# A change to a kernel

A Trainium2 kernel in Tile for eight cores. Each change is traced through the code before it is run; then its result is given, and at the end why.

## The inputs

From the reference program:

~~~python
D_MODEL = 1024
BATCH = 1
SEQ = 1024
DEPTH = 1
D_MIX = D_MODEL
D_HGRN = D_MIX // 2
D_CONV = D_MIX - D_HGRN
HGRN_HEAD_DIM = 128
HGRN_HEADS = D_HGRN // HGRN_HEAD_DIM
CHUNK = 64
CONV_WIDTH = 31
CONV_PAD = CONV_WIDTH // 2
N_IN = 5 * D_HGRN + 2 * D_CONV
PEER_HEADS = 8
PEER_KEYS = 128
PEER_EXPERTS = PEER_KEYS * PEER_KEYS
PEER_TOPK = 16
PEER_DKEY = 256
PEER_HALF = PEER_DKEY // 2
PEER_BLOCK = 128
EPS = 1e-6
kernel_name = 'hgrn2_conformer_peer_hybrid_encoder'
_drawn_inputs = setup_float32
def setup_float32(seed: int = 0) -> dict:
    key = jax.random.key(0)
    ks = jax.random.split(key, 24)
    nrm = jax.random.normal
    f32 = jnp.float32
    Dm = D_MODEL
    return {
        'x': nrm(ks[0], (BATCH, SEQ, Dm), f32),
        'c': nrm(ks[1], (BATCH, Dm), f32),
        'ada_w': nrm(ks[2], (DEPTH, Dm, 6 * Dm), f32) * (0.5 * Dm ** -0.5),
        'ada_b': nrm(ks[3], (DEPTH, 6 * Dm), f32) * 0.02,
        'norm_mix_g': 1.0 + 0.05 * nrm(ks[4], (DEPTH, Dm), f32),
        'w_in': nrm(ks[5], (DEPTH, Dm, N_IN), f32) * Dm ** -0.5,
        'lb_gamma_fwd': 0.1 * nrm(ks[6], (DEPTH + 1, D_HGRN), f32),
        'lb_gamma_bwd': 0.1 * nrm(ks[7], (DEPTH + 1, D_HGRN), f32),
        'hgrn_norm_g': 1.0 + 0.05 * nrm(ks[8], (DEPTH, D_HGRN), f32),
        'conv_w': nrm(ks[9], (DEPTH, CONV_WIDTH, D_CONV), f32) * CONV_WIDTH ** -0.5,
        'conv_b': 0.02 * nrm(ks[10], (DEPTH, D_CONV), f32),
        'conv_ln_g': 1.0 + 0.05 * nrm(ks[11], (DEPTH, D_CONV), f32),
        'conv_ln_b': 0.02 * nrm(ks[12], (DEPTH, D_CONV), f32),
        'w_out': nrm(ks[13], (DEPTH, D_MIX, Dm), f32) * D_MIX ** -0.5,
        'norm_ffn_g': 1.0 + 0.05 * nrm(ks[14], (DEPTH, Dm), f32),
        'peer_wq': nrm(ks[15], (DEPTH, Dm, PEER_HEADS * PEER_DKEY), f32) * Dm ** -0.5,
        'peer_keys1': nrm(ks[16], (DEPTH, PEER_KEYS, PEER_HALF), f32) * PEER_HALF ** -0.5,
        'peer_keys2': nrm(ks[17], (DEPTH, PEER_KEYS, PEER_HALF), f32) * PEER_HALF ** -0.5,
        'peer_u': nrm(ks[18], (DEPTH, PEER_EXPERTS, Dm), f32) * Dm ** -0.5,
        'peer_v': nrm(ks[19], (DEPTH, PEER_EXPERTS, Dm), f32),
        'final_ada_w': nrm(ks[20], (Dm, 2 * Dm), f32) * (0.5 * Dm ** -0.5),
        'final_ada_b': 0.02 * nrm(ks[21], (2 * Dm,), f32),
        'final_norm_g': 1.0 + 0.05 * nrm(ks[22], (Dm,), f32),
    }
def setup_float32(seed=0):
    import zlib
    import numpy as np
    out = dict(_drawn_inputs(seed))
    spreads = {}
    factors = {'norm_mix_g': 2.798,
     'lb_gamma_fwd': 8.0,
     'lb_gamma_bwd': 8.0,
     'hgrn_norm_g': 3.813,
     'conv_b': 16.163,
     'conv_ln_g': 11.946,
     'conv_ln_b': 29.683,
     'norm_ffn_g': 3.073}
    for name, (base, spread) in spreads.items():
        noise = np.random.default_rng([zlib.crc32(name.encode()), seed]).standard_normal(out[name].shape)
        drawn = base * np.exp(spread * noise) if base else spread * noise
        out[name] = __import__('jax').numpy.asarray(drawn.astype(out[name].dtype))
    for name, factor in factors.items():
        out[name] = (out[name] * factor).astype(out[name].dtype)
    return out
def setup_inputs():
    return {k: jnp.asarray(v).astype(jnp.bfloat16) for k, v in setup_float32(0).items()}
~~~

## The kernel

This version passes the check below. Parts that the changes do not touch are left out, as marked.

~~~python
import numpy as np
import concourse.bass as bass
import concourse.tile as tile
from concourse import mybir
from concourse.kernels.custom_comms.mesh import tile_mesh_einops_device
F32 = mybir.dt.float32
BF = mybir.dt.bfloat16
I32 = mybir.dt.int32
ALU = mybir.AluOpType
ACT = mybir.ActivationFunctionType
AX = mybir.AxisListType
ALL = ("core_a", "core_b", "hbm")
RG = [list(range(8))]
# ... lines 14 to 26 left out
def kernel(tc, ins, outs):
# ... lines 28 to 52 left out
    sel_d = nc.inline_tensor(sel_np, "sel_c")
    cm_d = nc.inline_tensor(cm_np, "cmask_c")
# ... lines 55 to 57 left out
    wq = ins["peer_wq"][0]
# ... lines 59 to 61 left out
    es = ExitStack()
    with es:
        persist = es.enter_context(tc.sbuf_pool(name="persist", bufs=1))
        psA = es.enter_context(tc.psum_pool(name="psA", bufs=1))
        psT = es.enter_context(tc.psum_pool(name="psT", bufs=2))
        def pa(name):
# ... lines 68 to 73 stand in the diff
        sel = persist.tile([128, 8, 128], BF, name="sel")
        ones = persist.tile([128, 128], BF, name="ones")
        nc.vector.memset(ones[:], 1.0)
        epsb = persist.tile([128, 1], F32, name="epsb")
# ... lines 78 to 81 left out
        h2h = persist.tile([128, 1024], BF, name="h2h")
        h2l = persist.tile([128, 1024], BF, name="h2l")
        g2bc = persist.tile([128, 1024], BF, name="g2bc")
        gfbc = persist.tile([128, 1024], BF, name="gfbc")
        fshbc = persist.tile([128, 1024], BF, name="fshbc")
# ... lines 87 to 92 stand in the diff
        def rsqrt(dst, src):
            n, w = src.shape
            nc.gpsimd.tensor_scalar(dst, src, EPS, None, ALU.add)
            nc.gpsimd.tensor_tensor(dst, dst, mhalf[0:n, 0:w], ALU.pow)
        def rsqrt_act(dst, src):
            n = src.shape[0]
            nc.scalar.activation(dst, src, ACT.Ln, bias=epsb[0:n])
            nc.scalar.activation(dst, dst, ACT.Exp, scale=-0.5)
# ... lines 101 to 104 left out
        veca = fp.tile([8, 128], BF, name="veca")
        vecb = fp.tile([12, 128], BF, name="vecb")
# ... lines 107 to 115 stand in the diff
            nc.sync.dma_start(out=adaw[:, a * 4:(a + 1) * 4, :],
                              in_=ada_w[a * 512:(a + 1) * 512, :].rearrange("(k p) c -> p k c", p=128))
        nc.sync.dma_start(out=fadaw[:], in_=fada_w.rearrange("(k p) c -> p k c", p=128))
        for a in range(4):
            nc.sync.dma_start(out=xs[:, 2 * a:2 * a + 2, :], in_=xv[:, 2 * a:2 * a + 2, :])
        wh = fp.tile([128, 3, 8, 128], BF, name="wh", tag="wh")
        for j, off in ((1, pid * 128 + 512), (0, head * 128), (2, head * 128 + 1536)):
            nc.sync.dma_start(out=wh[:, j, :, :], in_=w_in[:, bass.ds(off, 128)].rearrange("(k p) c -> p k c", p=128))
        xo = fp.tile([128, 1024], BF, name="xo")
        nc.sync.dma_start(out=xo[:], in_=x[bass.ds(pid * 128, 128), :])
        xh = fp.tile([32, 1024], BF, name="xh")
        nc.sync.dma_start(out=xh[0:16, :], in_=x[bass.ds((pid * 128 + 1008) % 1024, 16), :])
        nc.sync.dma_start(out=xh[16:32, :], in_=x[bass.ds((pid * 128 + 128) % 1024, 16), :])
        nc.gpsimd.affine_select(out=ident[:], in_=ones[:], pattern=[[-1, 128]], compare_op=ALU.is_equal, fill=0.0,
                                base=0, channel_multiplier=1)
# ... lines 131 to 135 left out
        nc.gpsimd.dma_start(out=cw[:], in_=ins["conv_w"][0].rearrange("w (k p) -> (w k) p", p=128))
        vload(nc.gpsimd, vecb, 0, ins["norm_mix_g"][0], 8)
# ... lines 138 to 145 stand in the diff
        nc.scalar.activation(csig[:], colc[:], ACT.Sigmoid)
        cact = fp.tile([128, 8], BF, name="cact")
# ... lines 148 to 150 left out
        ps = pa("mv")
        for j in range(6):
            for k in range(8):
                nc.tensor.matmul(ps[:, j:j + 1], lhsT=adaw[:, k, j * 128:(j + 1) * 128], rhs=cact[:, k:k + 1],
                                 start=(k == 0), stop=(k == 7))
        for j in range(2):
# ... lines 157 to 163 stand in the diff
        gath = persist.tile([128, 8, 8], F32, name="gath")
# ... lines 165 to 175 stand in the diff
        for i in range(8):
            nc.scalar.activation(junk[:], xs[:, i, :], ACT.Square, scale=1.0 / 32, accum_out=ssx[:, i:i + 1])
        def xscale(i):
            rsqrt(rsx[:, i:i + 1], ssx[:, i:i + 1])
            nc.vector.tensor_scalar(xs[:, i, :], xs[:, i, :], rsx[:, i:i + 1], None, ALU.mult)
        xscale(0)
        for i in range(8):
            if i < 7:
                xscale(i + 1)
            tp = pt("tpx")
            for k in range(8):
                nc.tensor.transpose(tp[:, k * 128:(k + 1) * 128], xs[:, i, k * 128:(k + 1) * 128], perm[:])
            eng = nc.scalar.copy if i >= 6 else nc.vector.tensor_copy
# ... lines 189 to 215 stand in the diff
        nc.vector.tensor_sub(lbd[:, 0:1], col[:, 8:9], col[:, 9:10])
        nc.vector.tensor_sub(lbd[:, 1:2], col[:, 10:11], col[:, 11:12])
        nc.vector.tensor_sub(lbd[:, 2:3], lbd[:, 1:2], lbd[:, 0:1])
        nc.vector.scalar_tensor_tensor(lbd[:, 3:4], lbd[:, 2:3], flags[:, 0:1], lbd[:, 0:1], ALU.mult, ALU.add)
# ... lines 220 to 232 left out
        wzq = fp.tile([128, 2, 8, 128], BF, name="wzq", tag="bb")
        wv = fp.tile([128, 8, 128], BF, name="wv", tag="e4")
        for k in range(8):
            if k % 2:
# ... lines 237 to 243 stand in the diff
        wc = wgc[:, :, 512:1536]
        un0 = persist.tile([128, 4, 1024], BF, name="un0", tag="ws")
        nc.sync.dma_start(out=un0[:], in_=ins["peer_u"][0][0:512, :].rearrange("(c p) d -> p c d", p=128))
        bz = fp.tile([128, 4], F32, name="bz")
        bv = fp.tile([128, 128], F32, name="bv")
        ps = pa("pb1")
# ... lines 250 to 261 left out
        vv = fp.tile([128, 8, 128], BF, name="vv", tag="r4")
        kf = fp.tile([128, 1024], BF, name="kf", tag="r5")
        logf = fp.tile([128, 1024], F32, name="logf", tag="h2")
        HS = [slice(0, 512), slice(512, 1024)]
        for hf in range(2):
# ... lines 267 to 272 left out
        for hf in range(2):
            nc.scalar.activation(logf[:, HS[hf]], sg[:, HS[hf]], ACT.Ln, scale=omlb[:], bias=lb[:])
        nc.scalar.preload_act_table_set("exp_and_others")
        bb = fp.tile([128, 1024], F32, name="bb", tag="bb2")
        for hf in range(2):
            ps = pa("pq")
            for k in range(8):
                nc.tensor.matmul(ps[:], lhsT=wzq[:, 0, k, :], rhs=xT[:, k, HS[hf]], start=(k == 0), stop=(k == 7))
            nc.scalar.activation(qz[:, HS[hf]], ps[:], ACT.Tanh, scale=0.5, bias=bz[:, 2:3])
            nc.vector.tensor_tensor_scan(bb[:, HS[hf]], smask[:], logf[:, HS[hf]], 0.0, ALU.mult, ALU.add)
            nc.vector.tensor_scalar(qz[:, HS[hf]], qz[:, HS[hf]], 0.5, 0.5, ALU.mult, ALU.add)
# ... lines 284 to 289 stand in the diff
                for k in range(8):
                    nc.tensor.matmul(ps[:, i * 128:(i + 1) * 128],
                                     lhsT=xT[:, k, (hf * 4 + i) * 128:(hf * 4 + i + 1) * 128],
# ... lines 293 to 305 stand in the diff
            for k in range(8):
                nc.tensor.transpose(tp[:, k * 128:(k + 1) * 128], xn[:, k * 128:(k + 1) * 128], ident[:])
            xn = fp2.tile([128, 1024], BF, name="xn")
            nc.vector.tensor_scalar(xn[0:32, :], xh[:], sso[0:32, 3:4], None, ALU.mult)
            th = pt("tph")
# ... lines 311 to 321 left out
        e1 = fp.tile([128, 1024], BF, name="e1")
        e2 = fp.tile([128, 1024], BF, name="e2")
        e3 = fp.tile([128, 1024], BF, name="e3")
# ... lines 325 to 327 left out
        qr, kr, qe, ku = e1, e2, e3, e4
        an = fp.tile([128, 16], F32, name="an")
# ... lines 330 to 345 stand in the diff
            nc.vector.tensor_tensor(bm[:, N, :], b3[:, N, :], b3[:, N, 31:32].broadcast_to([128, 8, 64]), ALU.subtract)
            nc.scalar.activation(e4[:, H], blf[:, H], ACT.Exp)
            nc.scalar.activation(an[:, N], b3[:, N, 63], ACT.Exp)
            nc.scalar.activation(e1[:, H], bmf[:, H], ACT.Exp)
            nc.scalar.activation(e2[:, H], bmf[:, H], ACT.Exp, scale=-1.0)
            nc.scalar.activation(e3[:, H], bb[:, H], ACT.Exp)
            nc.vector.tensor_mul(ku[:, H], kf[:, H], e4[:, H])
# ... lines 353 to 369 stand in the diff
            nc.gpsimd.tensor_copy(zz[:, 2, N, 32:64], qr3[:, N, 32:64])
# ... lines 371 to 392 stand in the diff
                nc.tensor.matmul(ps[:, i * 128:(i + 1) * 128], lhsT=kr1,
                                 rhs=qr[:, t * 128:(t + 1) * 128], start=True, stop=False)
                nc.tensor.matmul(ps[:, i * 128:(i + 1) * 128], lhsT=kr2, rhs=qr2, start=False, stop=True)
# ... lines 396 to 408 stand in the diff
                (nc.vector.tensor_copy if i % 2 else nc.scalar.copy)(
                    osend[:, bass.ds(dirn * (7 - 2 * t) + t, 1), :].rearrange("p a t -> p (a t)"), ps[:, i * 128:(i + 1) * 128])
        sgate = fp.tile([128, 4, 128], F32, name="sgate")
# ... lines 412 to 418 stand in the diff
                for k in range(8):
                    nc.tensor.matmul(ps[:, m * 128:(m + 1) * 128], lhsT=wg[:, k, m * 128:(m + 1) * 128],
                                     rhs=hoT[:, k, 16:144], start=(k == 0), stop=(k == 7))
            nc.scalar.activation(gs[:], ps[:].rearrange("p (m t) -> p m t", m=4), ACT.Tanh, scale=0.5)
            nc.vector.tensor_scalar(gs[:], gs[:], 0.5, 0.5, ALU.mult, ALU.add)
# ... lines 424 to 426 left out
        def conv_in(m):
            pz = pa("pca")
            for k in range(8):
                nc.tensor.matmul(pz[:, 160:320], lhsT=wc[:, k, 512 + m * 128:512 + (m + 1) * 128],
                                 rhs=hoT[:, k, :], start=(k == 0), stop=(k == 7))
            for k in range(8):
                nc.tensor.matmul(pz[:, 0:160], lhsT=wc[:, k, m * 128:(m + 1) * 128],
                                 rhs=hoT[:, k, :], start=(k == 0), stop=(k == 7))
            csg = fp2.tile([128, 160], F32, name="csg")
            nc.scalar.activation(csg[:], pz[:, 160:320], ACT.Tanh, scale=0.5)
            nc.vector.tensor_scalar(csg[:], csg[:], 0.5, 0.5, ALU.mult, ALU.add)
            nc.vector.tensor_tensor(hc[:, m, :], pz[:, 0:160], csg[:], ALU.mult)
            nc.vector.tensor_scalar(hc[:, m, 0:16], hc[:, m, 0:16], flags[:, 1:2], None, ALU.mult)
            nc.vector.tensor_scalar(hc[:, m, 144:160], hc[:, m, 144:160], flags[:, 2:3], None, ALU.mult)
        def conv(m):
            pc = pa("pcv")
            for w in range(31):
                nc.tensor.matmul(pc[:, 0:128], lhsT=dgs[m // 2][:, m % 2, w, :], rhs=hc[:, m, w + 1:w + 129],
# ... lines 445 to 518 stand in the diff
                for kk in range(4):
                    dg = fp2.tile([128, 128], BF, name="dg")
                    nc.vector.tensor_scalar(dg[:], ident[:], src[:, hf * 4 + kk:hf * 4 + kk + 1], None, ALU.mult)
                    nc.tensor.matmul(ps[:, kk * 128:(kk + 1) * 128], lhsT=ones[:], rhs=dg[:], start=True, stop=True)
                nc.scalar.copy(dst[:, hf * 512:(hf + 1) * 512], ps[:])
        g1bc = fp.tile([128, 1024], BF, name="g1bc", tag="e4")
        spread(g1bc, modC[:, 16:24])
# ... lines 526 to 549 stand in the diff
        nc.vector.tensor_scalar(hnb[:], h2[:], ss2[:, 3:4], None, ALU.mult)
        tp = pt("th2")
        for k in range(8):
            nc.tensor.transpose(tp[:, k * 128:(k + 1) * 128], hnb[:, k * 128:(k + 1) * 128], ident[:])
        for k in range(8):
            tk = tp[:, k * 128:(k + 1) * 128].rearrange("p (h t) -> p h t", h=2)
            if k % 2:
# ... lines 557 to 566 stand in the diff
            for j in range(4):
                m = m4 * 4 + j
                for k in range(8):
                    nc.tensor.matmul(ps[:, j * 128:(j + 1) * 128], lhsT=wqt[m // 8][:, k, (m % 8) * 128:(m % 8 + 1) * 128],
                                     rhs=hn2T[:, :, k, :], start=(k == 0), stop=(k == 7))
# ... lines 572 to 577 left out
                                 rhs=keysT[:, m % 2, :], start=True, stop=True)
# ... lines 579 to 584 stand in the diff
        spread(gfbc, gfc)
        spread(fshbc, modC[:, 48:56])
# ... lines 587 to 602 stand in the diff
            tmp = pp2.tile([128, 128], F32, name="tmp")
# ... lines 604 to 659 left out
        tp = pt("tsl")
        for j in range(3):
            nc.tensor.transpose(tp[:, j * 128:(j + 1) * 128], slots[:, j, :, :].rearrange("p h j -> p (h j)"), ident[:])
        slT = pp.tile([128, 3, 128], BF, name="slT")
        nc.vector.tensor_copy(slT[:], tp[:, 0:384].rearrange("p (j t) -> p j t", j=3))
# ... lines 665 to 670 stand in the diff
            if sub == 0:
                wsends.append((pp if ch % 2 == 0 else persist).tile([128, 8, 16, 32], BF, name="wsend", tag="ws"))
            wsend = wsends[ch]
            tt0 = ch * 32 + sub * 16
            def bc16(j):
                return slT[:, j, tt0:tt0 + 16].unsqueeze(1).broadcast_to([128, 128, 16])
            oa = pp2.tile([128, 128, 16], BF, name="oa")
            ob = pp2.tile([128, 128, 16], BF, name="ob")
# ... lines 679 to 681 left out
            for t4i in range(4):
                ps = pa("pw")
                for j in range(4):
                    t = t4i * 4 + j
                    nc.tensor.matmul(ps[:, j * 128:(j + 1) * 128], lhsT=ob[:, :, t], rhs=oa[:, :, t], start=True, stop=True)
                t0 = sub * 16 + t4i * 4
# ... lines 688 to 751 stand in the diff
~~~

## The check

Each version is built for the chip and then run in the instruction-level simulator with its race detector on. The run must end, and the outputs must be finite and agree with the reference within bounds. A version can fail by a data race, a semaphore race, a deadlock, NaN or inf, wrong values, a read of memory that it has not written, or a refusal by the build. The simulator fills memory that was never written with NaN and refuses most reads of bytes that still belong to an earlier tile. Tile gives a tile its slot at its first write; tiles of one tag take their slots in the order in which the code first writes them, while other ready work may be reordered; a deadlock over slots is found when the kernel is built. The race detector takes semaphore waits and drains, with what follows from them, as order. Queue order serves between TensorE's matmuls and transposes, except in the row-tile case below; on another engine it does not order a compute instruction's write after an earlier compute instruction's read, whatever the distance. It also counts as data races, when nothing orders them, two engines on one PSUM bank and 32-partition quadrant, reads included; two matmuls from different row tiles of one tiling mode into one bank and quadrant; and two Pool instructions in which different Q7 cores both read or both write the same 16 partitions, the cores being counted from each operand's start partition. A wait on an engine's compute instruction covers its earlier compute instructions. Most reads of SBUF or PSUM bytes last written under another tensor's name are refused, padding included.

## Change 1, to the kernel above

~~~diff
--- before.py
+++ after.py
@@ -68,6 +68,9 @@
             return psA.tile([128, 512], F32, tag="a", name=name, bufs=4)
         def pt(name):
             return psT.tile([128, 1024], BF, tag="t", name=name)
+        def pf2(name):
+            return psA.tile([128, 2048], BF, tag="f", name=name, bufs=1)
+        POOL, PE, DVE, SCA = (mybir.EngineType.Pool, mybir.EngineType.PE, mybir.EngineType.DVE, mybir.EngineType.Activation)
         ident = persist.tile([128, 128], BF, name="ident")
         flags = persist.tile([128, 4], F32, name="flags")
         cmask = persist.tile([128, 128], I32, name="cmask")
@@ -87,6 +90,7 @@
         hn2T = persist.tile([128, 2, 8, 64], BF, name="hn2T")
         iotai = persist.tile([128, 128], I32, name="iotai")
         keysT = persist.tile([128, 2, 128], BF, name="keysT")
+        pool_order = es.enter_context(tc.manual_schedule(engines={POOL}))
         front = ExitStack()
         fp = front.enter_context(tc.sbuf_pool(name="front", bufs=1))
         fp2 = front.enter_context(tc.sbuf_pool(name="front2", bufs=2))
@@ -107,9 +111,9 @@
         vec2 = fp.tile([32, 128], BF, name="vec2")
         def vload(eng, tl, row, ap, n):
             eng.dma_start(out=tl[row:row + n, :], in_=ap.rearrange("(k p) -> k p", p=128))
-        adaw = fp.tile([128, 8, 768], BF, name="adaw", tag="w16", bufs=3)
+        adaw = persist.tile([128, 8, 768], BF, name="adaw", tag="w16", bufs=3)
         fadaw = fp.tile([128, 8, 256], BF, name="fadaw", tag="h3")
-        xs = fp.tile([128, 8, 1024], BF, name="xs", tag="w16", bufs=3)
+        xs = persist.tile([128, 8, 1024], BF, name="xs", tag="w16", bufs=3)
         xv = x.rearrange("(i p) d -> p i d", p=128)
         vload(nc.sync, vecc, 0, ins["c"][0], 8)
         for a in range(2):
@@ -138,8 +142,17 @@
         nc.gpsimd.dma_start(out=vecb[8:10, :], in_=ins["lb_gamma_fwd"][:, bass.ds(head * 128, 128)])
         nc.gpsimd.dma_start(out=vecb[10:12, :], in_=ins["lb_gamma_bwd"][:, bass.ds(head * 128, 128)])
         nc.gpsimd.dma_start(out=flags[:], in_=flags_d[bass.ds(pid, 1), :, :].rearrange("a p f -> (a p) f"))
+        for row, ap, n in ((0, ins["norm_ffn_g"][0], 8), (8, ins["final_norm_g"], 8), (16, ins["hgrn_norm_g"][0], 4),
+                           (20, ins["conv_b"][0], 4), (24, ins["conv_ln_g"][0], 4), (28, ins["conv_ln_b"][0], 4)):
+            vload(nc.gpsimd, vec2, row, ap, n)
+        nc.gpsimd.dma_start(out=cmask[:], in_=cm_d[:, :])
+        keys = fp.tile([128, 2, 128], BF, name="keys")
+        nc.gpsimd.dma_start(out=keys[:, 0, :], in_=ins["peer_keys1"][0])
+        nc.gpsimd.dma_start(out=keys[:, 1, :], in_=ins["peer_keys2"][0])
+        nc.gpsimd.iota(iotai[:], [[1, 128]], base=0, channel_multiplier=0)
+        nc.gpsimd.dma_start(out=sel[:], in_=sel_d[:, :, :])
         colc = fp.tile([128, 8], F32, name="colc")
-        tp = pt("tpv")
+        tp = pf2("tpv")
         nc.tensor.transpose(tp[:, 0:8], vecc[:], ident[0:8, 0:8])
         nc.vector.tensor_copy(colc[:], tp[:, 0:8])
         csig = fp.tile([128, 8], F32, name="csig")
@@ -157,7 +170,7 @@
             for k in range(8):
                 nc.tensor.matmul(ps[:, 6 + j:7 + j], lhsT=fadaw[:, k, j * 128:(j + 1) * 128], rhs=cact[:, k:k + 1],
                                  start=(k == 0), stop=(k == 7))
-        tp = pt("tpa")
+        tp = pf2("tpa")
         nc.tensor.transpose(tp[:, 0:8], veca[:], ident[0:8, 0:8])
         nc.vector.tensor_copy(cola[:], tp[:, 0:8])
         nc.vector.tensor_add(pay[:], ps[:, 0:8], cola[:])
@@ -165,11 +178,11 @@
         tile_mesh_einops_device(tc, gath[:], pay[:], repeat="R p c -> S p R c", replica_groups=RG)
         modC = persist.tile([128, 64], F32, name="modC")
         cwT = fp.tile([128, 124], BF, name="cwT")
-        tp = pt("tpc")
+        tp = pf2("tpc")
         nc.tensor.transpose(tp[:, 0:124], cw[:], ident[0:124, 0:124])
         nc.vector.tensor_copy(cwT[:], tp[:, 0:124])
         cwv = cwT[:].rearrange("p (w m) -> p m w", m=4)
-        xT = fp.tile([128, 8, 1024], BF, name="xT", tag="w16", bufs=3)
+        xT = persist.tile([128, 8, 1024], BF, name="xT", tag="w16", bufs=3)
         junk = fp.tile([128, 1024], BF, name="junk")
         ssx = fp.tile([128, 8], F32, name="ssx")
         rsx = fp.tile([128, 8], F32, name="rsx")
@@ -189,27 +202,23 @@
             eng(xT[:, :, bass.ds((dirn * (7 - 2 * i) + i) * 128, 128)], tp[:].rearrange("p (k t) -> p k t", k=8))
         dgs = []
         for j in range(2):
-            dg = fp.tile([128, 2, 31, 128], BF, name=f"dgm{j}", tag="w16", bufs=3)
+            dg = persist.tile([128, 2, 31, 128], BF, name=f"dgm{j}", tag="w16", bufs=3)
             dgs.append(dg)
         def build_dg(m):
             nc.gpsimd.affine_select(out=dgs[m // 2][:, m % 2, :, :],
                                     in_=cwv[:, m, :].unsqueeze(2).broadcast_to([128, 31, 128]),
                                     pattern=[[0, 31], [-1, 128]], compare_op=ALU.is_equal, fill=0.0, base=0,
                                     channel_multiplier=1)
+        sso = fp.tile([128, 4], F32, name="sso")
+        nc.vector.memset(sso[:], 1.0)
+        nc.scalar.activation(junk[:], xo[:], ACT.Square, scale=1.0 / 32, accum_out=sso[:, 0:1])
+        nc.scalar.activation(junk[0:32, :], xh[:], ACT.Square, scale=1.0 / 32, accum_out=sso[0:32, 1:2])
+        hoT = fp.tile([128, 8, 160], BF, name="hoT")
+        rsqrt(sso[:, 2:4], sso[:, 0:2])
         build_dg(0)
-        for row, ap, n in ((0, ins["norm_ffn_g"][0], 8), (8, ins["final_norm_g"], 8), (16, ins["hgrn_norm_g"][0], 4),
-                           (20, ins["conv_b"][0], 4), (24, ins["conv_ln_g"][0], 4), (28, ins["conv_ln_b"][0], 4)):
-            vload(nc.gpsimd, vec2, row, ap, n)
-        nc.gpsimd.dma_start(out=cmask[:], in_=cm_d[:, :])
-        keys = fp.tile([128, 2, 128], BF, name="keys")
-        nc.gpsimd.dma_start(out=keys[:, 0, :], in_=ins["peer_keys1"][0])
-        nc.gpsimd.dma_start(out=keys[:, 1, :], in_=ins["peer_keys2"][0])
-        nc.gpsimd.iota(iotai[:], [[1, 128]], base=0, channel_multiplier=0)
-        nc.gpsimd.dma_start(out=sel[:], in_=sel_d[:, :, :])
-        for m in range(1, 4):
-            build_dg(m)
+        build_dg(1)
         col = fp.tile([128, 12], F32, name="col")
-        tp = pt("tpv")
+        tp = pf2("tpv")
         nc.tensor.transpose(tp[:, 0:12], vecb[:], ident[0:12, 0:12])
         nc.vector.tensor_copy(col[:], tp[:, 0:12])
         lbd = fp.tile([128, 4], F32, name="lbd")
@@ -237,7 +246,7 @@
                 nc.scalar.activation(wzq[:, :, k, :], wh[:, 0:2, k, :], ACT.Copy, scale=A1[:, k:k + 1])
             else:
                 nc.vector.tensor_scalar(wzq[:, :, k, :], wh[:, 0:2, k, :], A1[:, k:k + 1], None, ALU.mult)
-        wgc = fp.tile([128, 8, 1536], BF, name="wgc", tag="wgc")
+        wgc = persist.tile([128, 8, 1536], BF, name="wgc", tag="wgc")
         nc.vector.tensor_copy(wgc[0:1, 0, 0:1], A1[0:1, 0:1])
         nc.sync.dma_start(out=wgc[:], in_=w_in[:, 2048:3584].rearrange("(k p) c -> p k c", p=128))
         wg = wgc[:, :, 0:512]
@@ -284,6 +293,13 @@
             nc.vector.scalar_tensor_tensor(qf[:, HS[hf]], ps[:], bz[:, 0:1], qz[:, HS[hf]], ALU.add, ALU.mult)
         for k in range(8):
             nc.vector.tensor_scalar(wv[:, k, :], wh[:, 2, k, :], A1[:, k:k + 1], None, ALU.mult)
+        zz = fp.tile([128, 3, 16, 64], BF, name="zz", tag="wh")
+        nc.gpsimd.memset(zz[:], 0.0)
+        sT = fp.tile([128, 8, 128], BF, name="sT", tag="r1")
+        nc.gpsimd.memset(sT[:], 0.0)
+        build_dg(2)
+        abc = fp.tile([128, 128, 8], F32, name="abc", tag="bb")
+        nc.gpsimd.memset(abc[:, :, 0], 0.0)
         for hf in range(2):
             ps = pa("pv")
             for i in range(4):
@@ -293,13 +309,7 @@
                                      rhs=wv[:, k, :], start=(k == 0), stop=(k == 7))
             nc.vector.tensor_tensor(vv[:, hf * 4:(hf + 1) * 4, :], ps[:].rearrange("p (i t) -> p i t", i=4),
                                     bv[:].unsqueeze(1).broadcast_to([128, 4, 128]), ALU.add)
-        sso = fp.tile([128, 4], F32, name="sso")
-        nc.vector.memset(sso[:], 1.0)
-        nc.scalar.activation(junk[:], xo[:], ACT.Square, scale=1.0 / 32, accum_out=sso[:, 0:1])
-        nc.scalar.activation(junk[0:32, :], xh[:], ACT.Square, scale=1.0 / 32, accum_out=sso[0:32, 1:2])
-        hoT = fp.tile([128, 8, 160], BF, name="hoT")
         def own_tokens():
-            rsqrt(sso[:, 2:4], sso[:, 0:2])
             xn = fp2.tile([128, 1024], BF, name="xn")
             nc.vector.tensor_scalar(xn[:], xo[:], sso[:, 2:3], None, ALU.mult)
             tp = pt("tpo")
@@ -330,16 +340,11 @@
         kf3 = kf[:].rearrange("p (n c) -> p n c", c=64)
         e23 = e2[:].rearrange("p (n c) -> p n c", c=64)
         qr3 = qr[:].rearrange("p (n c) -> p n c", c=64)
-        zz = fp.tile([128, 3, 16, 64], BF, name="zz", tag="wh")
-        nc.gpsimd.memset(zz[:], 0.0)
-        sT = fp.tile([128, 8, 128], BF, name="sT", tag="r1")
-        nc.gpsimd.memset(sT[:], 0.0)
-        kuT = fp.tile([128, 8, 128], BF, name="kuT", tag="r3")
-        S0 = fp.tile([128, 128], F32, name="S0")
-        Sb = fp.tile([128, 16, 128], BF, name="Sb", tag="bb")
-        nc.gpsimd.memset(S0[:], 0.0)
-        nc.gpsimd.memset(Sb[:, 0, :], 0.0)
-        pus = []
+        kuT = fp.tile([128, 16, 128], BF, name="kuT")
+        nc.gpsimd.memset(kuT[:], 0.0)
+        Sb0 = fp.tile([128, 1024], BF, name="Sb0", tag="r3")
+        Sb1 = fp.tile([128, 1024], BF, name="Sb1", tag="h3")
+        SbS = [s_[:].rearrange("p (d n) -> p d n", n=8) for s_ in (Sb0, Sb1)]
         for hf in range(2):
             H, N = HS[hf], slice(hf * 8, hf * 8 + 8)
             nc.vector.tensor_tensor(bl[:, N, :], b3[:, N, 63:64].broadcast_to([128, 8, 64]), b3[:, N, :], ALU.subtract)
@@ -353,17 +358,21 @@
             tp = pt("tku")
             for i in range(4):
                 nc.tensor.transpose(tp[:, i * 128:(i + 1) * 128], ku[:, hf * 512 + i * 128:hf * 512 + (i + 1) * 128], ident[:])
-            nc.scalar.copy(kuT[:, hf * 4:hf * 4 + 4, :], tp[:, 0:512].rearrange("p (i t) -> p i t", i=4))
-            pu = [pa("pu0"), pa("pu1")]
             for par in range(2):
-                for j in range(4):
-                    n = hf * 8 + 2 * j + par
-                    if n == 15:
-                        continue
-                    p0 = 64 * par
-                    nc.tensor.matmul(pu[par][:, j * 128:(j + 1) * 128], lhsT=kuT[p0:p0 + 64, n // 2, :],
-                                     rhs=vv[p0:p0 + 64, n // 2, :], start=True, stop=True)
-            pus.append(pu)
+                P = slice(64 * par, 64 * par + 64)
+                nc.scalar.copy(kuT[P, hf * 8 + par:hf * 8 + 8:2, :], tp[P, 0:512].rearrange("p (i t) -> p i t", i=4))
+            pu = psA.tile([128, 128, 8], F32, name="pu", tag="f", bufs=1)
+            for j in range(8):
+                n = hf * 8 + j
+                for b in range(2):
+                    V = slice(64 * b, 64 * b + 64)
+                    nc.tensor.matmul(pu[:, V, j], lhsT=kuT[:, n, :], rhs=vv[:, n // 2, V], start=True, stop=True)
+            uv = pu[:].rearrange("p d n -> p (d n)")
+            nc.gpsimd.tensor_copy(abc[:, :, 1:8], an[:, hf * 8 + 1:hf * 8 + 8].unsqueeze(1).broadcast_to([128, 128, 7]))
+            if hf == 1:
+                nc.vector.scalar_tensor_tensor(pu[:, :, 0], Sb0[:].rearrange("p (d n) -> p d n", n=8)[:, :, 7], an[:, 8:9],
+                                               pu[:, :, 0], ALU.mult, ALU.add)
+            nc.vector.tensor_tensor_scan((Sb0, Sb1)[hf][:], abc[:].rearrange("p d n -> p (d n)"), uv, 0.0, ALU.mult, ALU.add)
             nc.vector.tensor_mul(qr[:, H], qf[:, H], e1[:, H])
             nc.vector.tensor_mul(zz[:, 0, N, 0:32], kf3[:, N, 0:32], e23[:, N, 0:32])
             nc.vector.tensor_mul(zz[:, 1, N, 32:64], kf3[:, N, 32:64], e23[:, N, 32:64])
@@ -371,22 +380,11 @@
             nc.vector.tensor_mul(qe[:, H], qf[:, H], e3[:, H])
         own_tokens()
         col2 = fp.tile([128, 32], F32, name="col2")
-        tp = pt("tpc")
+        tp = pf2("tpc")
         nc.tensor.transpose(tp[:, 0:32], vec2[:], ident[0:32, 0:32])
         nc.vector.tensor_copy(col2[:], tp[:, 0:32])
-        def states(hf, Sp):
-            for m in range(8):
-                n = hf * 8 + m
-                if n == 15:
-                    continue
-                Sn = fp2.tile([128, 128], F32, name="Sn", bufs=3)
-                nc.vector.scalar_tensor_tensor(Sn[:], Sp[:], an[:, n:n + 1],
-                                               pus[hf][m % 2][:, (m // 2) * 128:(m // 2 + 1) * 128], ALU.mult, ALU.add)
-                nc.gpsimd.tensor_copy(Sb[:, n + 1, :], Sn[:])
-                Sp = Sn
-            return Sp
         def scores(hf):
-            ps = psA.tile([128, 512], F32, tag="f", name="psc", bufs=2)
+            ps = pa("psc")
             for i in range(4):
                 t = hf * 4 + i
                 kr1, kr2, qr2 = [zz[:, j, 2 * t:2 * t + 2, :].rearrange("p n c -> p (n c)") for j in range(3)]
@@ -396,13 +394,13 @@
             nc.vector.copy_predicated(sT[:, hf * 4:(hf + 1) * 4, :], cmask[:].unsqueeze(1).broadcast_to([128, 4, 128]), ps[:].rearrange("p (i t) -> p i t", i=4))
         osend = fp.tile([128, 8, 128], BF, name="osend", tag="r5")
         def outputs(hf):
-            ps = psA.tile([128, 512], F32, tag="f", name="po", bufs=2)
+            ps = pa("po")
             for i in range(4):
                 t = hf * 4 + i
                 nc.tensor.matmul(ps[:, i * 128:(i + 1) * 128], lhsT=vv[:, t, :], rhs=sT[:, t, :], start=True, stop=False)
-                for j in range(2):
+                for j in range(0 if t else 1, 2):
                     n = 2 * t + j
-                    nc.tensor.matmul(ps[:, i * 128 + j * 64:i * 128 + (j + 1) * 64], lhsT=Sb[:, n, :],
+                    nc.tensor.matmul(ps[:, i * 128 + j * 64:i * 128 + (j + 1) * 64], lhsT=SbS[(n - 1) // 8][:, :, (n - 1) % 8],
                                      rhs=qe[:, n * 64:(n + 1) * 64], start=False, stop=(j == 1))
             for i in range(4):
                 t = hf * 4 + i
@@ -412,7 +410,7 @@
         gs = fp.tile([128, 4, 128], F32, name="gs", tag="c1")
         hc = fp.tile([128, 4, 160], BF, name="hc")
         cy = fp.tile([128, 4, 128], F32, name="cy", tag="c2")
-        cyb = fp.tile([128, 4, 128], BF, name="cyb")
+        cyb = fp.tile([128, 4, 128], BF, name="cyb", tag="e3")
         def gate():
             ps = pa("pg")
             for m in range(4):
@@ -445,74 +443,23 @@
                                  start=(w == 0), stop=(w == 30))
             nc.scalar.activation(cy[:, m, :], pc[:, 0:128], ACT.Identity, bias=col2[:, 20 + m:21 + m])
             nc.vector.tensor_copy(cyb[:, m, :], cy[:, m, :])
-        Sp = states(0, S0)
         scores(0)
         scores(1)
-        Sp = states(1, Sp)
         gate()
         conv_in(0)
         outputs(0)
         outputs(1)
         orecv = fp.tile([128, 8, 128], BF, name="orecv", tag="r2")
         tile_mesh_einops_device(tc, orecv[:], osend[:], rearrange="R p S t -> S p R t", replica_groups=RG)
-        wo = fp.tile([128, 8, 1024], BF, name="wo", tag="w16", bufs=3)
-        nc.vector.tensor_copy(wo[0:1, 0, 0:1], osend[0:1, 0, 0:1])
+        wo = persist.tile([128, 8, 1024], BF, name="wo", tag="w16", bufs=3)
         nc.sync.dma_start(out=wo[:], in_=w_out.rearrange("(k p) c -> p k c", p=128))
-        for m in range(1, 4):
-            conv_in(m)
-        un1 = fp.tile([128, 12, 1024], BF, name="un1", tag="wgc")
-        nc.sync.dma_start(out=un1[:], in_=ins["peer_u"][0][512:2048, :].rearrange("(c p) d -> p c d", p=128))
-        for m in range(4):
-            conv(m)
-        wqt = []
-        for j in range(2):
-            wqh = fp.tile([128, 8, 1024], BF, name=f"wq{j}", tag="w16", bufs=3)
-            nc.sync.dma_start(out=wqh[:], in_=wq[:, j * 1024:(j + 1) * 1024].rearrange("(k p) c -> p k c", p=128))
-            wqt.append(wqh)
-        def u_transpose(c):
+        def u_transpose(c, act):
             un = un0[:, c, :] if c < 4 else un1[:, c - 4, :]
             tp = pt("tu")
             for k in range(8):
                 nc.tensor.transpose(tp[:, k * 128:(k + 1) * 128], un[:, k * 128:(k + 1) * 128], ident[:])
-            eng = nc.scalar.copy if c % 2 else nc.vector.tensor_copy
+            eng = nc.scalar.copy if act else nc.vector.tensor_copy
             eng(uT[:, :, c * 128:(c + 1) * 128], tp[:].rearrange("p (k t) -> p k t", k=8))
-        of = fp.tile([128, 4, 128], F32, name="of", tag="c1")
-        for m in range(4):
-            nc.vector.tensor_add(of[:, m, :], orecv[:, m, :], orecv[:, 4 + m, ::-1])
-        osq = fp.tile([128, 4, 128], BF, name="osq", tag="r1")
-        nc.scalar.activation(osq[:], of[:], ACT.Square, scale=128.0 ** -0.5)
-        pon = psA.tile([128, 512], F32, tag="f", name="pon", bufs=2)
-        nc.tensor.matmul(pon[:], lhsT=ones[:], rhs=osq[:].rearrange("p m t -> p (m t)"), start=True, stop=True)
-        nc.scalar.preload_act_table_set("natural_log_exp_and_others")
-        ol = fp.tile([128, 512], F32, name="ol", tag="h2")
-        rsqrt_act(ol[:], pon[:])
-        nc.vector.tensor_mul(of[:], of[:], sgate[:])
-        oT = fp.tile([128, 8, 128], BF, name="oT", tag="e1")
-        nc.vector.tensor_mul(oT[:, 0:4, :], of[:], ol[:].rearrange("p (m t) -> p m t", m=4))
-        pm = pa("pmu")
-        for m in range(4):
-            nc.tensor.matmul(pm[:, 0:128], lhsT=ones[:], rhs=cyb[:, m, :], start=(m == 0), stop=(m == 3))
-        u_transpose(0)
-        u_transpose(1)
-        cmu = fp.tile([128, 128], F32, name="cmu")
-        nc.scalar.mul(cmu[:], pm[:, 0:128], 1.0 / 512)
-        cd = fp.tile([128, 4, 128], F32, name="cd", tag="r3")
-        nc.vector.tensor_tensor(cd[:], cy[:], cmu[:].unsqueeze(1).broadcast_to([128, 4, 128]), ALU.subtract)
-        csq = fp.tile([128, 4, 128], BF, name="csq")
-        nc.scalar.activation(csq[:], cd[:], ACT.Square, scale=512.0 ** -0.5)
-        pm = pa("pvar")
-        for m in range(4):
-            nc.tensor.matmul(pm[:, 0:128], lhsT=ones[:], rhs=csq[:, m, :], start=(m == 0), stop=(m == 3))
-        crs = fp.tile([128, 128], F32, name="crs")
-        rsqrt_act(crs[:], pm[:, 0:128])
-        nc.scalar.preload_act_table_set("exp_and_others")
-        nc.vector.tensor_tensor(cd[:], cd[:], crs[:].unsqueeze(1).broadcast_to([128, 4, 128]), ALU.mult)
-        for m in range(4):
-            nc.vector.tensor_scalar(cd[:, m, :], cd[:, m, :], col2[:, 24 + m:25 + m], col2[:, 28 + m:29 + m], ALU.mult, ALU.add)
-        cs = fp.tile([128, 4, 128], F32, name="cs", tag="e2")
-        nc.scalar.activation(cs[:], cd[:], ACT.Tanh, scale=0.5)
-        nc.vector.tensor_scalar(cs[:], cs[:], 0.5, 0.5, ALU.mult, ALU.add)
-        nc.vector.tensor_tensor(oT[:, 4:8, :], cd[:], cs[:], ALU.mult)
         def spread(dst, src):
             for hf in range(2):
                 ps = pa("pbc")
@@ -526,24 +473,79 @@
         A2 = fp.tile([128, 8], F32, name="A2")
         nc.vector.scalar_tensor_tensor(A2[:], modC[:, 32:40], 1.0, col2[:, 0:8], ALU.add, ALU.mult)
         for j in range(2):
-            tp = pt("tpk")
+            tp = pf2("tpk")
             nc.tensor.transpose(tp[:, 0:128], keys[:, j, :], ident[:])
             nc.vector.tensor_copy(keysT[:, j, :], tp[:, 0:128])
-        u_transpose(2)
-        u_transpose(3)
-        h2 = fp.tile([128, 1024], F32, name="h2", tag="h3")
+        for c in range(1, 4):
+            u_transpose(c, c % 2)
+        comb = tc.manual_schedule(engines={PE, DVE, SCA})
+        comb.__enter__()
+        for m in range(1, 4):
+            conv_in(m)
+        for m in range(4):
+            conv(m)
+        of = fp.tile([128, 4, 128], F32, name="of", tag="c1")
+        for m in range(4):
+            nc.vector.tensor_add(of[:, m, :], orecv[:, m, :], orecv[:, 4 + m, ::-1])
+        un1 = persist.tile([128, 12, 1024], BF, name="un1", tag="wgc")
+        for b in range(2):
+            nc.vector.tensor_copy(un1[0:1, 6 * b, 0:1], of[0:1, 3, 0:1])
+            nc.sync.dma_start(out=un1[:, 6 * b:6 * b + 6, :],
+                              in_=ins["peer_u"][0][512 + 768 * b:1280 + 768 * b, :].rearrange("(c p) d -> p c d", p=128))
+        wqt = []
+        for j in range(2):
+            wqh = persist.tile([128, 8, 1024], BF, name=f"wq{j}", tag="w16", bufs=3)
+            nc.sync.dma_start(out=wqh[:], in_=wq[:, j * 1024:(j + 1) * 1024].rearrange("(k p) c -> p k c", p=128))
+            wqt.append(wqh)
+        osq = fp.tile([128, 4, 128], BF, name="osq", tag="r1")
+        nc.scalar.activation(osq[:], of[:], ACT.Square, scale=128.0 ** -0.5)
+        pm = pa("pmu")
+        for m in range(4):
+            nc.tensor.matmul(pm[:, 0:128], lhsT=ones[:], rhs=cyb[:, m, :], start=(m == 0), stop=(m == 3))
+        pon = pa("pon")
+        nc.tensor.matmul(pon[:], lhsT=ones[:], rhs=osq[:].rearrange("p m t -> p (m t)"), start=True, stop=True)
+        cmu = fp.tile([128, 128], F32, name="cmu")
+        nc.scalar.mul(cmu[:], pm[:, 0:128], 1.0 / 512)
+        cd = fp.tile([128, 4, 128], F32, name="cd", tag="r3")
+        nc.vector.tensor_tensor(cd[:], cy[:], cmu[:].unsqueeze(1).broadcast_to([128, 4, 128]), ALU.subtract)
+        csq = fp.tile([128, 4, 128], BF, name="csq", tag="r5")
+        nc.scalar.activation(csq[:], cd[:], ACT.Square, scale=512.0 ** -0.5)
+        nc.scalar.preload_act_table_set("natural_log_exp_and_others")
+        ol = fp.tile([128, 512], F32, name="ol", tag="h2")
+        rsqrt_act(ol[:], pon[:])
+        nc.vector.tensor_mul(of[:], of[:], sgate[:])
+        pv2 = pa("pvar")
+        for m in range(4):
+            nc.tensor.matmul(pv2[:, 0:128], lhsT=ones[:], rhs=csq[:, m, :], start=(m == 0), stop=(m == 3))
+        crs = fp.tile([128, 128], F32, name="crs")
+        rsqrt_act(crs[:], pv2[:, 0:128])
+        nc.scalar.preload_act_table_set("exp_and_others")
+        u_transpose(0, 1)
+        oT = fp.tile([128, 8, 128], BF, name="oT", tag="e1")
+        nc.vector.tensor_mul(oT[:, 0:4, :], of[:], ol[:].rearrange("p (m t) -> p m t", m=4))
+        nc.vector.tensor_tensor(cd[:], cd[:], crs[:].unsqueeze(1).broadcast_to([128, 4, 128]), ALU.mult)
+        for m in range(4):
+            nc.vector.tensor_scalar(cd[:, m, :], cd[:, m, :], col2[:, 24 + m:25 + m], col2[:, 28 + m:29 + m], ALU.mult, ALU.add)
+        cs = fp.tile([128, 4, 128], F32, name="cs", tag="e2")
+        nc.scalar.activation(cs[:], cd[:], ACT.Tanh, scale=0.5)
+        nc.vector.tensor_scalar(cs[:], cs[:], 0.5, 0.5, ALU.mult, ALU.add)
+        nc.vector.tensor_mul(oT[:, 4:8, :], cd[:], cs[:])
+        h2 = fp.tile([128, 1024], F32, name="h2", tag="h1")
         pmix = [pa("pmix0"), pa("pmix1")]
         for n, ks in enumerate(([0, 1, 2, 3], [4, 5, 6, 7])):
             for hf in range(2):
                 for k in ks:
                     nc.tensor.matmul(pmix[hf][:], lhsT=oT[:, k, :], rhs=wo[:, k, HS[hf]], start=(k == 0), stop=(k == 7))
+            if n == 0:
+                u_transpose(4, 0)
+                u_transpose(5, 1)
         ss2 = fp.tile([128, 4], F32, name="ss2")
         for hf in range(2):
             nc.vector.tensor_mul(h2[:, HS[hf]], pmix[hf][:], g1bc[:, HS[hf]])
             nc.vector.tensor_add(h2[:, HS[hf]], h2[:, HS[hf]], xo[:, HS[hf]])
             nc.scalar.activation(junk[:, HS[hf]], h2[:, HS[hf]], ACT.Square, scale=1.0 / 32, accum_out=ss2[:, hf:hf + 1])
-        for c in range(4, 8):
-            u_transpose(c)
+        u_transpose(6, 0)
+        u_transpose(7, 1)
         nc.vector.tensor_add(ss2[:, 2:3], ss2[:, 0:1], ss2[:, 1:2])
         rsqrt(ss2[:, 3:4], ss2[:, 2:3])
         hnb = fp2.tile([128, 1024], BF, name="hnb", tag="xn")
@@ -557,10 +559,14 @@
                 nc.scalar.activation(hn2T[:, :, k, :], tk, ACT.Identity, scale=A2[:, k:k + 1], bias=modC[:, 24 + k:25 + k])
             else:
                 nc.vector.tensor_scalar(hn2T[:, :, k, :], tk, A2[:, k:k + 1], modC[:, 24 + k:25 + k], ALU.mult, ALU.add)
-        for c in range(8, 16):
-            u_transpose(c)
+        comb.__exit__(None, None, None)
+        hall = persist.tile([128, 2, 8, 8, 64], BF, name="hall", tag="w16", bufs=3)
+        for hf in range(2):
+            tile_mesh_einops_device(tc, hall[:, hf], hn2T[:, hf, :, :], repeat="R p k t -> S p R k t", replica_groups=RG)
         nc.gpsimd.tensor_copy(h2h[:], h2[:])
         nc.gpsimd.tensor_sub(h2l[:], h2[:], h2h[:])
+        for c in range(8, 10):
+            u_transpose(c, c % 2)
         skey = persist.tile([128, 16, 128], F32, name="skey", tag="ws")
         for m4 in range(4):
             ps = pa("pqy")
@@ -579,6 +585,12 @@
             nc.vector.scalar_tensor_tensor(
                 skey[:, m4 * 4:(m4 + 1) * 4, :].bitcast(I32), ps2[:].rearrange("p (j n) -> p j n", j=4).bitcast(I32),
                 -128, iotai[:].unsqueeze(1).broadcast_to([128, 4, 128]), ALU.bitwise_and, ALU.bitwise_or)
+        vts = []
+        for a in range(2):
+            vt = persist.tile([128, 8, 1024], BF, name=f"vt{a}", tag="w16", bufs=3)
+            nc.gpsimd.tensor_copy(vt[0:1, 0, 0:1], hall[0:1, 1, 0, 0, 0:1])
+            nc.sync.dma_start(out=vt[:], in_=ins["peer_v"][0][a * 1024:(a + 1) * 1024, :].rearrange("(c p) d -> p c d", p=128))
+            vts.append(vt)
         gfc = fp.tile([128, 8], F32, name="gfc")
         nc.vector.scalar_tensor_tensor(gfc[:], modC[:, 56:64], 1.0, col2[:, 8:16], ALU.add, ALU.mult)
         spread(g2bc, modC[:, 40:48])
@@ -587,16 +599,6 @@
         front.close()
         pp = es.enter_context(tc.sbuf_pool(name="peer", bufs=1, reuse_waits="tile"))
         pp2 = es.enter_context(tc.sbuf_pool(name="peer2", bufs=2, reuse_waits="tile"))
-        halls = []
-        for hf in range(2):
-            hall = pp.tile([128, 8, 8, 64], BF, name=f"hall{hf}")
-            tile_mesh_einops_device(tc, hall[:], hn2T[:, hf, :, :], repeat="R p k t -> S p R k t", replica_groups=RG)
-            halls.append(hall)
-        vt = pp.tile([128, 16, 1024], BF, name="vt")
-        nc.vector.tensor_copy(vt[0:1, 0, 0:1], halls[1][0:1, 0, 0, 0:1])
-        for c4 in range(4):
-            nc.sync.dma_start(out=vt[:, c4 * 4:(c4 + 1) * 4, :],
-                              in_=ins["peer_v"][0][c4 * 512:(c4 + 1) * 512, :].rearrange("(c p) d -> p c d", p=128))
         Ag = pp.tile([128, 16, 8, 8, 16], BF, name="Ag")
         tops = pp.tile([128, 16, 16], F32, name="tops")
         for m in range(16):
@@ -665,6 +667,7 @@
         irep = pp.tile([128, 128, 16], BF, name="irep")
         nc.gpsimd.iota(irep[:], [[1, 128], [0, 16]], base=0, channel_multiplier=0, allow_small_or_imprecise_dtypes=True)
         wrs = []
+        wrall = persist.tile([128, 3, 8, 16, 32], BF, name="wrall", tag="wgc")
         wsends = []
         def w_build(step):
             ch, sub = divmod(step, 2)
@@ -688,64 +691,84 @@
                 nc.scalar.copy(wsend[:, :, :, t0:t0 + 4].rearrange("p S c t -> p (S c) t"),
                                ps[:].rearrange("p (t e) -> p e t", t=4))
             if sub == 1:
-                wr = pp.tile([128, 8, 16, 32], BF, name=f"wr{ch}", tag="wr", bufs=3)
-                tile_mesh_einops_device(tc, wr[:], wsend[:], rearrange="R p S c t -> S p R c t", replica_groups=RG)
+                wr = wrall[:, ch] if ch < 3 else pp.tile([128, 8, 16, 32], BF, name="wr3", tag="ws")[:]
+                tile_mesh_einops_device(tc, wr, wsend[:], rearrange="R p S c t -> S p R c t", replica_groups=RG)
                 wrs.append(wr)
         for hf in range(2):
             for c in range(16):
+                if hf == 0 and c < 6:
+                    u_transpose(c + 10, c % 2)
                 ps = pa("pact")
                 for k in range(8):
                     nc.tensor.matmul(ps[:], lhsT=uT[:, k, c * 128:(c + 1) * 128],
-                                     rhs=halls[hf][:, :, k, :], start=(k == 0), stop=(k == 7))
+                                     rhs=hall[:, hf, :, k, :], start=(k == 0), stop=(k == 7))
                 nc.scalar.activation(Ag[:, c, hf * 4:(hf + 1) * 4, :, :],
                                      ps[:].rearrange("p (R q t) -> p q R t", R=8, q=4), ACT.Gelu)
                 if hf == 1 and c % 2 == 1:
                     w_build(c // 2)
         groups = [(0, 4), (4, 7), (7, 8)]
         ss3 = pp.tile([128, 4], F32, name="ss3")
-        def pf(g, j):
+        gelu_done = nc.scalar.preload_act_table_set("natural_log_exp_and_others")
+        ym = tc.manual_schedule(engines={PE})
+        ym.__enter__()
+        outv = out[0].rearrange("(r p) d -> p r d", p=128)
+        pfins = {}
+        def group_start(g):
+            rows = slice(groups[g][0] * 16, groups[g][1] * 16)
+            np_ = rows.stop - rows.start
             if g % 2:
-                return psT.tile([128, 512], F32, tag="t", name=f"pfin{j}")
-            return psA.tile([128, 512], F32, tag="f", name=f"pfin{j}", bufs=2)
-        for g, (q0, q1) in enumerate(groups):
-            np_ = (q1 - q0) * 16
-            rows = slice(q0 * 16, q1 * 16)
-            pfin = [pf(g, j) for j in range(2)]
+                pfin = [psT.tile([128, 512], F32, tag="t", name=f"pfin{j}") for j in range(2)]
+            else:
+                pfb = psA.tile([128, 2, 512], F32, tag="f", name="pfin", bufs=1)
+                pfin = [pfb[:, 0, :], pfb[:, 1, :]]
+            pfins[g] = pfin
             for hf in range(2):
-                sl = slice(hf * 512, (hf + 1) * 512)
-                nc.tensor.matmul(pfin[hf][0:np_, :], lhsT=ident[:, rows], rhs=h2h[:, sl], start=True, stop=False)
-                nc.tensor.matmul(pfin[hf][0:np_, :], lhsT=ident[:, rows], rhs=h2l[:, sl], start=False, stop=False)
-            for q in range(q0, q1):
-                wr = wrs[q // 2]
-                t0 = (q % 2) * 16
-                wv = wr[:].rearrange("p R c t -> p c R t")[:, :, :, t0:t0 + 16]
-                nc.vector.tensor_tensor(Ag[:, :, q, :, :], Ag[:, :, q, :, :], wv, ALU.mult)
-                ysend = pp2.tile([128, 1024], BF, name="ysend", tag="oa")
-                for hf in range(2):
-                    sl = slice(hf * 512, (hf + 1) * 512)
-                    ps = pa("py")
-                    for c in range(16):
-                        nc.tensor.matmul(ps[:], lhsT=Ag[:, c, q, :, :].rearrange("p R t -> p (R t)"),
-                                         rhs=vt[:, c, sl], start=(c == 0), stop=(c == 15))
-                    nc.vector.tensor_mul(ysend[:, sl], ps[:], g2bc[:, sl])
-                yrecv = pp2.tile([128, 1024], BF, name="yrecv", tag="ob")
-                tile_mesh_einops_device(tc, yrecv[:], ysend[:], rearrange="R (S a) d -> S (R a) d", replica_groups=RG)
-                for hf in range(2):
-                    nc.tensor.matmul(pfin[hf][0:np_, :], lhsT=sel[:, q, rows], rhs=yrecv[:, hf * 512:(hf + 1) * 512],
-                                     start=False, stop=(q == q1 - 1))
+                nc.tensor.matmul(pfin[hf][0:np_, :], lhsT=ident[:, rows], rhs=h2h[:, HS[hf]], start=True, stop=False)
+                nc.tensor.matmul(pfin[hf][0:np_, :], lhsT=ident[:, rows], rhs=h2l[:, HS[hf]], start=False, stop=False)
+        def expert_sum(q):
+            wr = wrs[q // 2]
+            t0 = (q % 2) * 16
+            wv = wr.rearrange("p R c t -> p c R t")[:, :, :, t0:t0 + 16]
+            nc.vector.tensor_tensor(Ag[:, :, q, :, :], Ag[:, :, q, :, :], wv, ALU.mult)
+            ysend = pp2.tile([128, 1024], BF, name="ysend", tag="oa")
+            for hf in range(2):
+                ps = pa("py")
+                for c in range(16):
+                    nc.tensor.matmul(ps[:], lhsT=Ag[:, c, q, :, :].rearrange("p R t -> p (R t)"),
+                                     rhs=vts[c // 8][:, c % 8, HS[hf]], start=(c == 0), stop=(c == 15))
+                nc.vector.tensor_mul(ysend[:, HS[hf]], ps[:], g2bc[:, HS[hf]])
+            yrecv = pp2.tile([128, 1024], BF, name="yrecv", tag="ob")
+            tile_mesh_einops_device(tc, yrecv[:], ysend[:], rearrange="R (S a) d -> S (R a) d", replica_groups=RG)
+            return yrecv
+        def reduce(q, yrecv):
+            g = [i for i, (a, b) in enumerate(groups) if a <= q < b][0]
+            rows = slice(groups[g][0] * 16, groups[g][1] * 16)
+            np_ = rows.stop - rows.start
+            if q == groups[g][0]:
+                group_start(g)
+            pfin = pfins[g]
+            for hf in range(2):
+                nc.tensor.matmul(pfin[hf][0:np_, :], lhsT=sel[:, q, rows], rhs=yrecv[:, HS[hf]],
+                                 start=False, stop=(q == groups[g][1] - 1))
+            if q < groups[g][1] - 1:
+                return
             zj = pp.tile([128, 1024], BF, name="zj", tag="irep")
             zo = pp2.tile([128, 1024], BF, name="zo")
             for hf in range(2):
-                sl = slice(hf * 512, (hf + 1) * 512)
-                nc.scalar.activation(zj[0:np_, sl], pfin[hf][0:np_, :], ACT.Square, scale=1.0 / 32, accum_out=ss3[0:np_, hf:hf + 1])
+                nc.scalar.activation(zj[0:np_, HS[hf]], pfin[hf][0:np_, :], ACT.Square, scale=1.0 / 32, accum_out=ss3[0:np_, hf:hf + 1])
             nc.vector.tensor_add(ss3[0:np_, 2:3], ss3[0:np_, 0:1], ss3[0:np_, 1:2])
-            rsqrt(ss3[0:np_, 3:4], ss3[0:np_, 2:3])
-            outv = out[0].rearrange("(r p) d -> p r d", p=128)
+            rsqrt_act(ss3[0:np_, 3:4], ss3[0:np_, 2:3])
             for hf in range(2):
-                sl = slice(hf * 512, (hf + 1) * 512)
                 z1 = pp2.tile([128, 512], F32, name="z1", tag="tz")
-                nc.vector.scalar_tensor_tensor(z1[0:np_, :], pfin[hf][0:np_, :], ss3[0:np_, 3:4], gfbc[0:np_, sl], ALU.mult, ALU.mult)
-                nc.vector.tensor_add(zo[0:np_, sl], z1[0:np_, :], fshbc[0:np_, sl])
-                oall = pp.tile([128, 8, 512], BF, name="oall", tag=f"hall{hf}")
-                tile_mesh_einops_device(tc, oall[0:np_], zo[0:np_, sl], repeat="R p d -> S p R d", replica_groups=RG)
-                (nc.sync, nc.scalar)[hf].dma_start(out=outv[rows, :, sl], in_=oall[0:np_])
+                nc.vector.scalar_tensor_tensor(z1[0:np_, :], pfin[hf][0:np_, :], ss3[0:np_, 3:4], gfbc[0:np_, HS[hf]], ALU.mult, ALU.mult)
+                nc.vector.tensor_add(zo[0:np_, HS[hf]], z1[0:np_, :], fshbc[0:np_, HS[hf]])
+            oall = persist.tile([128, 8, 1024], BF, name="oall", tag="w16", bufs=3)
+            tile_mesh_einops_device(tc, oall[0:np_], zo[0:np_, :], repeat="R p d -> S p R d", replica_groups=RG)
+            (nc.sync, nc.scalar)[g % 2].dma_start(out=outv[rows, :, :], in_=oall[0:np_])
+        yr = expert_sum(0)
+        for q in range(1, 8):
+            yn = expert_sum(q)
+            reduce(q - 1, yr)
+            yr = yn
+        reduce(7, yr)
+        ym.__exit__(None, None, None)
~~~

### Trace

1. Hunks in order.
- 68: `pf2` takes PSUM tag "f", bufs=1, [128, 2048] BF; engine names.
- 87: `pool_order`, a manual Pool order for the whole kernel.
- 107, 165, 189, 237: `adaw`, `xs`, `xT`, `dgm0`, `dgm1`, `wgc` move to `persist`.
- 138: Pool loads and the iota come earlier; `tpv`, `tpa`, `tpc` use "f".
- 189: `sso` work comes earlier; the loop over `build_dg` goes; `build_dg(0)` and `build_dg(1)` stand.
- 284: `zz`, `sT` memsets, `build_dg(2)`, `abc` under "bb".
- 293, 330: `sso` lines leave; `kuT` [128,16,128], `Sb0`, `Sb1`.
- 353: `pu`, a scan in place of the state loop.
- 371, 396: `states` goes; "psc" and "po" use tag "a"; `outputs` reads `SbS`.
- 412: `cyb` shares "e3".
- 445, 526: the mixing tail is reordered under `comb`; `un1`, `wq` in `persist`; `h2` under "h1".
- 557, 579, 587: one `hall`, two `vt` halves under "w16".
- 665, 688: `wrall` under "wgc", `wr3` under "ws"; the tail is pipelined, `oall` under "w16".

2. PSUM: does "f" fit? Tag "a" is four tiles of 2 KiB, so 4 banks. "t" is two tiles of 1024 BF, so 2 banks. "f" is one buffer: 2048 BF, 128*8 F32 or 2*512 F32 are each 4096 bytes, so 2 banks. The total is 8 of 8.

3. Does a `pu` matmul cross a bank? `pu[:, V, j]` with V=0:64 spans element j to 63*8+j, at most 511, bank 0. V=64:128 begins at 512+j, bank 1. All are `start=True, stop=True`, so clearing bits in a bank takes no partial sum: per the Trainium skill (PSUM page), `first_mm` clears bits, not data.

4. Is `kuT` right? For hf=0, par=0 the slice `0:8:2` is 0,2,4,6 on partitions 0-63; par=1 gives 1,3,5,7 on 64-127. For hf=1, par=1 it is 9,11,13,15. Transpose i holds chunks 2i and 2i+1, so n=2i+par matches. The other 64 partitions are zero from `nc.gpsimd.memset(kuT[:], 0.0)`, so K=128 against `vv[:, n // 2, V]` adds only the own half.

5. Does the scan equal the recurrence? `abc[:, :, 0]` is 0, so each d restarts: at n=0 the state is u0, at n=1 an[1]*u0+u1, at n=7 the state after chunk 7. For hf=1, `pu[:, :, 0]` first gets `Sb0[...7]*an[8]`. `abc[:, :, 1:8]` takes `an[:, 9:16]`, seven values. The added DVE op has one PSUM tensor input (`pu`) and an fp32 PSUM output; the scan has one PSUM input too. Both are legal. `outputs` at n=1 reads SbS[0] column 0, at n=8 SbS[0] column 7, at n=15 SbS[1] column 6; n=0 is skipped by `range(0 if t else 1, 2)`, where the state is zero. The group at t=0 still ends with j=1. The carry is rounded to BF once at chunk 7, which is small.

6. The "w16" tag has three slots. First writes run `adaw` (A), `xs` (B), `xT` (C), `dgm0` (A), `dgm1`, whose first write is now `build_dg(2)` (B), `wo` (C), `wq0`, `wq1`, `hall`, `vt0`, `vt1`, `oall`. `dgm1` takes bytes that held another tile, `xs` by rotation. Does the Pool order lock? `build_dg(2)` follows `memset(zz)`, which waits for `wh`; the last printed reader of `wh` is the `wv` loop just above. No Pool instruction printed ahead of it depends on a later one. No cycle is seen.

7. Who writes all of `dgm0` and `dgm1`? `build_dg(m)` writes `dgs[m // 2][:, m % 2, :, :]`.
- m=0 writes dgm0 half 0.
- m=1 writes dgm0 half 1.
- m=2 writes dgm1 half 0.
- m=3 would write dgm1 half 1.

Before, `for m in range(1, 4): build_dg(m)` covered m=1,2,3. That loop is removed. The calls now are `build_dg(0)`, `build_dg(1)` in hunk 189 and `build_dg(2)` in hunk 284. Is `build_dg(3)` elsewhere among the added lines? Hunks 293, 330, 353, 371, 445 and 526 contain none. The left-out lines are unchanged from a version whose loop already made the fourth call, and nothing printed suggests a second.

8. Who reads that half? `for m in range(4): conv(m)` stays, now inside `comb`. At m=3, w=0 the operand is `dgs[m // 2][:, m % 2, w, :]`, that is `dgm1[:, 1, 0, :]`; w runs to 30. No printed instruction has written these 31*128 elements under the name `dgm1`. The half covers bytes 7936 to 15871 per partition of the slot. With `xs` as the former owner (16384 bytes), these bytes were written under `xs`. The read is therefore of bytes that still belong to an earlier tile; `conv(0)` to `conv(2)` read written halves. No reordering supplies the missing writer.

9. Could something earlier stop the run? `vec2`, `cmask`, `keys`, `iotai` and `sel` are written before their readers. `sso` gets its memset, then the two accumulations, then `rsqrt(sso[:, 2:4], ...)` before `own_tokens`. `own_tokens` no longer calls it, and the values are in place. `Sb1` under "h3" succeeds released tiles; `fadaw` is last read by the modulation matmuls.

10. Space: `kuT` adds 4096 bytes as its own tag, while `S0` (512), `Sn` (3*512), `csq` (1024) and `cyb` (1024) leave. These cancel exactly. The other `front` tiles that moved to `persist` remain at the same sizes, but the full sum in the peer phase cannot be formed from the print; `vt`, the two halls and the `wr` slots leave it there.

11. Later places. "wgc": `wgc`, `un1`, `wrall` are each 24576 bytes; `un1` is last read at hf=0, c=5 (`u_transpose(15)`), before `wrall` is first written at hf=1. `wr3` takes pp "ws" after `wsend` 2 has been sent. `oall` of group 1 needs a slot; `reduce(6)` follows `expert_sum(7)`, the last reader of `vts`. In `comb`, `pmix1` needs a fourth "a" slot, and `pmu`, `pon` are released by Scalar reads placed earlier. None locks.

12. Weighing. The missing fourth call to `build_dg` is certain on every schedule and lies in the front of the kernel, ahead of any effect on values. The read at `conv(3)` meets bytes not written for `dgm1`, which the simulator refuses. A build refusal for space or for the new manual orders remains possible but has no printed line behind it. The forecast is a refused read of another tile's data.

Verdict before the run: it reads memory that it has not written, or goes out of bounds (chance of passing: 4 in 100).

### Result

The version read memory that it had not written, or went out of bounds.

~~~text
concourse.bass_interp.WorkerFailure: Worker process crashed during simulation: 1 (exit code 1), 2 (exit code 1), 3 (exit code 1), 4 (exit code 1), 5 (exit code 1), 6 (exit code 1), 7 (exit code 1), 8 (exit code 1)
Worker 1 raised RuntimeError: Attempt to read data for sbuf tensor dgm1_396 (id: 49) accessed memory that's potentially conflicting with
- xs_146 (line 116, id: 29)
(The other workers' errors are in this exception's `raised`, and on stderr.)
~~~

## Trying a fix

Steps 7 and 8 found this fault: dgm1_396 in the message is `dgm1`, whose unwritten second half `conv(3)` reads, and xs_146 is `xs`, the former owner of that "w16" slot. The repair restores the missing `build_dg(3)` beside `build_dg(2)`, which waits for the same slot.

~~~diff
--- before.py
+++ after.py
@@ -299,4 +299,5 @@
         nc.gpsimd.memset(sT[:], 0.0)
         build_dg(2)
+        build_dg(3)
         abc = fp.tile([128, 128, 8], F32, name="abc", tag="bb")
         nc.gpsimd.memset(abc[:, :, 0], 0.0)
~~~

With the added call all four halves are written before `conv` reads them. It takes no new slot, and in the manual Pool order it follows an instruction with the same input and slot, so it brings no new lock. The failing version already got through the build. What remains is a second fault behind `conv(3)`: a race or a stale read in the reordered tail. That risk is moderate. Chance of passing: 86 in 100.

The patched version passed the check.

The run confirms that the added `build_dg(3)` is enough for this check; the patched version was not run on a chip. It cures the fault: `dgm1[:, 1, :, :]` now receives its own taps. No part of the change is given up. In the manual Pool order the call stands ahead of the `abc` and `kuT` memsets, which therefore follow it.

## Why change 1 failed

The deciding rule comes from the stated check: most reads of bytes that still belong to an earlier tile are refused, and this one was. A tile's slot changes owner at its first write, here `build_dg(2)`, but that write fills only half of `dgm1`.

Before the change, `for m in range(1, 4): build_dg(m)` protected the read.

A chip would be harmed as well (not run): by the code, the matmuls of `conv(3)` would use leftover scaled `x` as convolution weights for those 128 channels and give wrong values.

The trace in hindsight. The forecast was right. Steps 7 and 8 decided it, and they hold.

Step 7 rested in part on left-out lines: "nothing printed suggests a second". The result settles that no fourth call stood there ahead of the read. The patched version keeps the `pu` scan, the "w16" order, `pool_order` and the space of the change, so the open doubts of steps 5, 6, 10 and 12 cause no failure in this check.

To carry over. When a change moves or splits a loop of calls that fill parts of a tile, list each index the old calls covered and find it among the new ones ahead of the first reader of the part that it fills. In a tag with shared slots, an unfilled part holds the earlier tile's bytes, where an earlier tile wrote there.
